# A change to a kernel

A Trainium2 kernel in Tile. Each change is traced through the code before it is run; then its result is given, and at the end why.

## The inputs

From the reference program:

~~~python
D_MODEL = 1024
BATCH = 1
SEQ = 1024
DEPTH = 2
N_A_LAYERS = DEPTH // 2
N_B_LAYERS = DEPTH - N_A_LAYERS
GLA_HEADS = 4
GLA_KEY_DIM = D_MODEL // 2
GLA_VAL_DIM = D_MODEL
GLA_HK = GLA_KEY_DIM // GLA_HEADS
GLA_HV = GLA_VAL_DIM // GLA_HEADS
GLA_GATE_RANK = 16
GLA_GATE_NORM = 16.0
GLA_CHUNK = 64
A_PROJ = 2 * GLA_KEY_DIM + 2 * GLA_VAL_DIM + GLA_GATE_RANK
SWA_HEAD_DIM = 64
SWA_Q_HEADS = D_MODEL // SWA_HEAD_DIM
SWA_GROUP = 8
SWA_KV_HEADS = SWA_Q_HEADS // SWA_GROUP
WINDOW = 128
BLOCK = 128
KV_PROJ = 2 * SWA_KV_HEADS * SWA_HEAD_DIM
REL_BUCKETS = 32
REL_MAX_DIST = 128
D_FF = 4 * D_MODEL
EPS = 1e-6
NEG = -1e30
kernel_name = "yoco_gla_swa_sink_hybrid"
_drawn_inputs = setup_inputs
def setup_inputs(seed: int = 0) -> dict:
    key = jax.random.key(seed)
    ks = jax.random.split(key, 20)
    f32 = jnp.float32
    def w(k, shape, fan_in, scale=1.0):
        return jax.random.normal(k, shape, f32) * (scale * fan_in ** -0.5)
    def gain(k, shape):
        return 1.0 + 0.02 * jax.random.normal(k, shape, f32)
    return {
        "x": jax.random.normal(ks[0], (BATCH, SEQ, D_MODEL), f32),
        "a_w_in": w(ks[1], (N_A_LAYERS, D_MODEL, A_PROJ), D_MODEL),
        "a_w_gk2": w(ks[2], (N_A_LAYERS, GLA_GATE_RANK, GLA_KEY_DIM), GLA_GATE_RANK),
        "a_b_gk": 0.1 * jax.random.normal(ks[3], (N_A_LAYERS, GLA_KEY_DIM), f32),
        "a_onorm": gain(ks[4], (N_A_LAYERS, GLA_HV)),
        "a_w_out": w(ks[5], (N_A_LAYERS, GLA_VAL_DIM, D_MODEL), GLA_VAL_DIM),
        "kv_norm": gain(ks[6], (D_MODEL,)),
        "w_kv": w(ks[7], (D_MODEL, KV_PROJ), D_MODEL),
        "b_w_q": w(ks[8], (N_B_LAYERS, D_MODEL, SWA_Q_HEADS * SWA_HEAD_DIM), D_MODEL),
        "b_sinks": 0.5 * jax.random.normal(ks[9], (N_B_LAYERS, SWA_Q_HEADS), f32),
        "b_w_out": w(ks[10], (N_B_LAYERS, SWA_Q_HEADS * SWA_HEAD_DIM, D_MODEL), D_MODEL),
        "rel_table": 0.5 * jax.random.normal(ks[11], (REL_BUCKETS, SWA_Q_HEADS), f32),
        "ln_mix": gain(ks[12], (DEPTH, D_MODEL)),
        "ln_mlp": gain(ks[13], (DEPTH, D_MODEL)),
        "w_up": w(ks[14], (DEPTH, D_MODEL, D_FF), D_MODEL),
        "w_down": w(ks[15], (DEPTH, D_FF, D_MODEL), D_FF, scale=0.5),
        "ln_final": gain(ks[16], (D_MODEL,)),
    }
def setup_inputs(seed=0):
    import zlib
    import numpy as np
    out = dict(_drawn_inputs(seed))
    spreads = {}
    factors = {'a_onorm': 5.334, 'kv_norm': 8.0, 'b_sinks': 23.581, 'ln_mlp': 3.782, 'ln_final': 8.064}
    for name, (base, spread) in spreads.items():
        noise = np.random.default_rng([zlib.crc32(name.encode()), seed]).standard_normal(out[name].shape)
        drawn = base * np.exp(spread * noise) if base else spread * noise
        out[name] = __import__('jax').numpy.asarray(drawn.astype(out[name].dtype))
    for name, factor in factors.items():
        out[name] = (out[name] * factor).astype(out[name].dtype)
    return out
~~~

## The kernel

This version passes the check below. Parts that the changes do not touch are left out, as marked.

~~~python
import math
from contextlib import ExitStack
import concourse.bass as bass
import concourse.tile as tile
from concourse import mybir
from concourse.masks import make_identity
from concourse._compat import with_exitstack
F32 = mybir.dt.float32
F32R = mybir.dt.float32r
U32 = mybir.dt.uint32
U8 = mybir.dt.uint8
AF = mybir.ActivationFunctionType
ALU = mybir.AluOpType
P = 128
D = 1024
T = 1024
NT = T // P
KD = D // P
HALF = 512
# ... lines 20 to 23 left out
FF = 4096
NF = FF // P
HEADS = 16
HD = 64
# ... lines 28 to 45 left out
):
    nc = tc.nc
    const = ctx.enter_context(tc.tile_pool(name="const", bufs=1))
    raws = ctx.enter_context(tc.tile_pool(name="raws", bufs=3))
    wts = ctx.enter_context(tc.tile_pool(name="wts", bufs=12))
    acts = ctx.enter_context(tc.tile_pool(name="acts", bufs=36))
    stats = ctx.enter_context(tc.tile_pool(name="stats", bufs=24))
    dram = ctx.enter_context(tc.tile_pool(name="dram", bufs=1, space=bass.MemoryType.DRAM))
    psum = ctx.enter_context(tc.tile_pool(name="psum", bufs=2, space=bass.MemoryType.PSUM))
    def raw_block(shape, name):
        return raws.tile(shape, F32, tag="raw", name=name)
    def wt_block(shape, name):
        return wts.tile(shape, F32R, tag="wt", name=name)
    def act_block(shape, name, dt=F32):
        return acts.tile(shape, dt, tag="act", name=name)
    def stat(name, n=8):
        return stats.tile([P, n], F32, tag="stat", name=name)
    def bank(tag, name, shape=None):
        return psum.tile(shape or [P, HALF], F32, tag=tag, name=name)
# ... lines 65 to 69 left out
    def transpose(*args):
        ins = nc.tensor.transpose(*args)
        if pinned["PE"]:
            tc.keep_in_program_order(ins)
    nc.scalar.preload_act_table_set("natural_log_exp_and_others")
    ident = const.tile([P, P], F32, name="ident")
    make_identity(nc, ident)
    def split(src, shape, name, alloc, lo_eng):
        hi = alloc(shape, f"{name}_hi")
        lo = alloc(shape, f"{name}_lo")
        nc.scalar.copy(hi, src)
        lo_eng.tensor_sub(lo, src, hi.bitcast(F32))
        return hi, lo
    def mm3(ps, lhs, rhs, first, last, **kw):
        matmul(ps, lhsT=lhs[0], rhs=rhs[0], start=first, stop=False, **kw)
        matmul(ps, lhsT=lhs[0], rhs=rhs[1], start=False, stop=False, **kw)
        matmul(ps, lhsT=lhs[1], rhs=rhs[0], start=False, stop=last, **kw)
    def rstd_of(ss, n, name):
        v = stat(f"{name}_v", 1)
        r = stat(f"{name}_r", 1)
# ... lines 90 to 94 left out
        nc.vector.tensor_scalar(t, t, -0.5, 1.5, ALU.mult, ALU.add)
        nc.vector.tensor_mul(r, r, t)
        return r
    def gain_rows(vec, name):
        g = act_block([P, D], name)
        nc.sync.dma_start(g, vec.partition_broadcast(P))
# ... lines 101 to 108 stand in the diff
            return self.part(k, half, 0, HALF)
        def tok(self, k, t):
            return self.part(k, t // 4, (t % 4) * P, (t % 4 + 1) * P)
    def scaled(h, gain, name):
        hs = act_block([P, D], f"{name}_hs")
        ss = stat(f"{name}_ss", 1)
        nc.scalar.activation(hs, h, AF.Square, accum_out=ss)
        r = rstd_of(ss, D, name)
        if gain is None:
            nc.gpsimd.tensor_scalar(hs, h, r, 1.0, ALU.mult, ALU.mult)
        else:
            nc.vector.scalar_tensor_tensor(hs, h, r, gain, ALU.mult, ALU.mult)
        return hs
    def norm_tile(hn, t, h, gain, name):
# ... lines 123 to 128 stand in the diff
                k = q * 4 + j
                transpose(ps[:, j * P:(j + 1) * P], hs[:, k * P:(k + 1) * P], ident)
            pv = ps.rearrange("p (k c) -> p k c", k=4)
            for j in range(2):
                src = pv[:, 2 * j:2 * j + 2, :]
                hi = hn.hi[half][2 * q + j][:, :, c:c + P]
                nc.scalar.copy(hi, src)
                nc.vector.tensor_sub(hn.lo[half][2 * q + j][:, :, c:c + P], src, hi.bitcast(F32))
    def load_cols(w, c0, c1, name):
        raw = raw_block([P, KD, c1 - c0], f"{name}_raw")
        nc.sync.dma_start(raw, w[:, c0:c1].rearrange("(k p) c -> p k c", p=P))
        return raw
    def load_rows(w, k, name):
        raw = raw_block([P, D], f"{name}_raw")
        nc.sync.dma_start(raw, w[k * P:(k + 1) * P, :])
        return raw
    def proj_weights(w, name, k0, k1, in_acts):
        parts = []
        for k in range(k0, k1):
            alloc = (lambda s, nm: act_block(s, nm, F32R)) if k in in_acts else wt_block
            parts.append(split(load_rows(w, k, f"{name}{k}"), [P, D], f"{name}{k}", alloc,
# ... lines 150 to 153 left out
    hn = Normed("hna")
    x_in = {}
    def x_load(t, alloc):
        x_in[t] = alloc([P, D], f"x{t}")
        nc.sync.dma_start(x_in[t], xv[t * P:(t + 1) * P, :])
    x_load(0, act_block)
    g_mix0 = gain_rows(ln_mix[0], "g_mix0")
    x_load(1, act_block)
    def x_norm(t):
        norm_tile(hn, t, x_in[t], g_mix0, "na")
# ... lines 164 to 166 left out
    for t in range(2, 4):
        x_load(t, act_block)
    gla_ctx = ExitStack()
    small = gla_ctx.enter_context(tc.tile_pool(name="gla", bufs=3))
    glr_raw = raw_block([P, KD, 16], "glr_raw")
    nc.sync.dma_start(glr_raw, w_in[:, 3072:3088].rearrange("(k p) c -> p k c", p=P))
    glr_w = small.tile([P, KD, 32], F32R, name="glr_w", bufs=1)
    gk2_raw = raw_block([32, 512], "gk2_raw")
# ... lines 175 to 177 left out
    glrT = act_block([P, T], "glrT", F32R)
# ... lines 179 to 182 left out
    not_first = small.tile([P, HALF], U8, name="not_first", bufs=1)
# ... lines 184 to 194 left out
    def glr_part(half, c0, c1):
        ps = bank("x2", f"glr_ps{half}_{c0}")[:32, 0:c1 - c0]
        for k in range(KD):
            hi, lo = hn.part(k, half, c0, c1)
# ... lines 199 to 206 left out
    class Head:
# ... lines 208 to 212 left out
        def decay(self, half):
            h = self.h
            s = slice(half * HALF, (half + 1) * HALF)
            t1, t2, t3 = (e[:, s] for e in self.e)
# ... lines 217 to 241 left out
    def og_split(t, tags=("x2", "x2")):
        ogT = (act_block([P, KD, P], f"ogTh{t}", F32R), act_block([P, KD, P], f"ogTl{t}", F32R))
        for q in range(2):
# ... lines 245 to 249 left out
            hi = ogT[0][:, q * 4:(q + 1) * 4, :]
# ... lines 251 to 255 left out
    def vg_weights(h):
        parts = []
        for q in range(4):
            raw = raw_block([P, 2, 512], f"wvg{h}_{q}_raw")
            rows = w_in[q * 256:(q + 1) * 256, :]
# ... lines 261 to 280 left out
    hs = {t: scaled(x_in[t], g_mix0, f"na{t}") for t in (2, 3)}
    ps_qk = []
    for half in range(2):
        ps_qk.append([bank("mm", f"q0_{half}"), bank("sc", f"k0_{half}")])
        for i in range(2):
            c0, c1 = i * 256, (i + 1) * 256
# ... lines 287 to 304 left out
    for h in range(GLA_HEADS):
# ... lines 306 to 324 left out
        for e, src in enumerate((qtv[:, :, 0, :], q_odd)):
# ... lines 326 to 345 left out
            sg = small.tile([P, 256], F32, tag="s1", name=f"sg{h}_{n}")
# ... lines 347 to 354 left out
        def inner(n, v, sg):
# ... lines 356 to 363 left out
            ah = small.tile([P, 2, P], F32R, tag="at", name=f"ah{h}_{n}", bufs=1)
# ... lines 365 to 372 left out
            if n + 1 < NT:
# ... lines 374 to 382 left out
                nc.scalar.copy(sh[:, 0], s_new)
                nc.vector.tensor_sub(sh[:, 1], s_new, sh[:, 0].bitcast(F32))
                state.update(full=s_new, split=(sh[:, 0], sh[:, 1]))
# ... lines 386 to 391 left out
        kn = [act_block([P, NT, P], f"kn{h}_{i}", F32R) for i in range(2)]
        for q in range(2):
            ps = bank("tp", f"kn{h}_{q}")
            for j in range(4):
                n = q * 4 + j
                transpose(ps[:, j * P:(j + 1) * P], kp[:, n * P:(n + 1) * P], ident)
            ks = slice(q * 4, (q + 1) * 4)
            pv = ps.rearrange("p (k c) -> p k c", k=4)
            nc.scalar.copy(kn[0][:, ks, :], pv)
            nc.vector.tensor_sub(kn[1][:, ks, :], pv, kn[0][:, ks, :].bitcast(F32))
        for n in range(1, NT):
# ... lines 403 to 405 left out
        if h == GLA_HEADS - 1:
            og_first = og_split(0, ("sc", "mm"))
        inner(NT - 1, *prev)
    gla_ctx.close()
    def proj_tile(lhs, wo, h, name, ks):
        ps = [bank(("mm", "sc")[half], f"{name}_{half}") for half in range(2)]
        k0 = ks[0][0]
        for kk in ks:
            for half in range(2):
                s = slice(half * HALF, (half + 1) * HALF)
# ... lines 416 to 418 left out
        for half in range(2):
            s = slice(half * HALF, (half + 1) * HALF)
            nc.vector.tensor_add(h[:, s], h[:, s], ps[half])
    K_ALL = (range(0, 3), range(3, KD))
    class Blocks:
        NAMES = ("b11", "b21", "b22", "t1", "t2", "t3", "t4")
        def __init__(self, name):
            self.name, self.tiles = name, {}
        def alloc(self, op, j):
            self.tiles[op, j] = [act_block([P, 2, HALF], f"{self.name}_{op}{w}{j}", F32R) for w in ("h", "l")]
        def cols(self, op, k):
            return tuple(z[:, k % 2, :] for z in self.tiles[op, k // 2])
        def first_half(self, t, hs):
            if t == 0:
# ... lines 433 to 438 stand in the diff
                for i in range(4):
                    k = q * 4 + i
                    transpose(ps[:, i * P:(i + 1) * P], hs[:, k * P:(k + 1) * P], ident)
                pv = ps.rearrange("p (k c) -> p k c", k=4)
                for j in range(2):
# ... lines 444 to 449 stand in the diff
                for op in ("b22", "t1", "t2", "t3", "t4"):
                    self.alloc(op, j)
# ... lines 452 to 481 stand in the diff
        for t in range(NT):
            if t < len(begun):
                ht = begun[t]
            else:
                ht = act_block([P, D], f"{name}h{t}")
                nc.sync.dma_start(ht, res_of(t))
            lhs = nxt
            if t + 1 < NT:
                nxt = lhs_of(t + 1)
            proj_tile(lhs, wo, ht, f"{name}{t}", K_ALL[1:] if t < len(begun) else K_ALL)
            nc.sync.dma_start(mlp.h_in[t * P:(t + 1) * P, :], ht)
# ... lines 493 to 504 stand in the diff
        PAIRS = NF // 2
        GROUPS = (3, 3, 3, 3, 2, 2)
# ... lines 507 to 525 stand in the diff
            for f in (2 * p, 2 * p + 1):
                r = self.extra([P, KD, P], f"wu{self.layer}_{f}")
# ... lines 528 to 534 stand in the diff
                st["s"] = [raw_block([P, 2, 4, P], f"s{self.layer}_{p}_{i}") for i in range(2)]
                s1, s2, s3, s4 = (z[:, i] for z in st["s"] for i in range(2))
                nc.vector.tensor_add(s1, a21, a22)
                nc.vector.tensor_sub(s2, s1, a11)
                nc.vector.tensor_sub(s3, a11, a21)
                nc.vector.tensor_sub(s4, a12, s2)
            src = {"a11": a11, "a12": a12, "a22": a22}.get(op)
# ... lines 542 to 559 stand in the diff
            self.up_c11(st)
        def up_c1(self, st):
            nc.scalar.copy(st["u"][0][:, 0:HALF], st["x"])
        def up_c11(self, st):
            c11 = st["u"][0][:, 0:HALF]
            nc.vector.tensor_add(c11, c11, st["z"])
        def up(self, p):
            ly = self.layer
            begun = p in self.pairs
# ... lines 569 to 580 stand in the diff
            nc.scalar.copy(u2[:, hi], y)
            self.up_product(x, self.up_op(p, "s2"), "t2", False, False)
            nc.scalar.copy(u1[:, hi], x)
            if not begun:
                st["z"] = bank("x2", f"uz{ly}_{p}")
                self.up_product(st["z"], self.up_op(p, "a12"), "b21", True, True)
                self.up_c11(st)
            self.up_product(x, self.up_op(p, "s3"), "t3", False, False)
            nc.vector.tensor_add(u2[:, hi], u2[:, hi], x)
            self.up_product(y, self.up_op(p, "s4"), "b22", False, True)
            nc.vector.tensor_add(u1[:, hi], u1[:, hi], y)
            self.up_product(x, self.up_op(p, "a22"), "t4", False, True)
# ... lines 593 to 646 stand in the diff
                a, b = pr.ops(prod, alloc)
                mm3(ps, (a[:, 0, s], a[:, 1, s]), (b[:, 0, :], b[:, 1, :]), first and i == 0,
                    i == len(pairs) - 1, skip_group_check=not (first and last))
        def gather(self, j, row, col, ps):
            h = self.hres[row * 4 + j][:, col * HALF:(col + 1) * HALF]
            nc.vector.tensor_add(h, h, ps)
# ... lines 653 to 662 stand in the diff
                pairs = [self.Pair(self, p) for p in range(p0, p0 + n)]
                p0 += n
                if p0 < self.PAIRS:
                    x = [bank(("mm", "sc")[j // 2], f"dx{ly}_{g}_{j}") for j in range(4)]
                    order = (("p1", x, True, (0, 0)), ("p2", z, g == 0, None), ("p6", x, False, (0, 1)),
# ... lines 668 to 680 stand in the diff
                            if to:
                                self.gather(j, *to, b)
                    continue
                before_last()
                made = [0]
                def alloc(s, nm):
                    made[0] += 1
                    return wt_block(s, nm) if made[0] <= 12 else act_block(s, nm, F32R)
                for j in range(4):
# ... lines 690 to 700 stand in the diff
                            finish(j)
                    finish(4 + j)
            self.ctx.close()
        def run(self, finish, before_last):
# ... lines 705 to 711 stand in the diff
        nc.sync.dma_start(oh, one_hot)
        rel = act_block([BUCKETS, HEADS], "rel")
        nc.sync.dma_start(rel, rel_table)
        ps = bank("x2", "band_ps")
        matmul(ps[:HEADS, 0:P], lhsT=rel, rhs=oh, start=True, stop=True)
# ... lines 717 to 724 stand in the diff
    gq = const.tile([P, KD, 1], F32, name="gq")
    nc.sync.dma_start(gq, ln_mix[1].rearrange("(k p o) -> p k o", p=P, o=1), allow_slow_non_contiguous=True)
    gkv = const.tile([P, KD, 1], F32, name="gkv")
    nc.sync.dma_start(gkv, kv_norm.rearrange("(k p o) -> p k o", p=P, o=1), allow_slow_non_contiguous=True)
    sinks = const.tile([P, HEADS, 1], F32, name="sinks")
    nc.sync.dma_start(sinks, b_sinks[0].rearrange("(h o) -> h o", o=1).partition_broadcast(P))
    def gained(w, c0, c1, g, name):
        raw = load_cols(w, c0, c1, name)
        nc.vector.tensor_mul(raw, raw, g.broadcast_to([P, KD, c1 - c0]))
        return split(raw, [P, KD, c1 - c0], name, wt_block, nc.gpsimd)
    def proj_T(w, half, tag, name):
        ps = bank(tag, name)
        for k in range(KD):
            mm3(ps, (w[0][:, k, :], w[1][:, k, :]), hn.cols(k, half), k == 0, k == KD - 1)
        return ps
    kv = {}
    def kv_weights():
        kv["wk"] = gained(w_kv, 0, P, gkv, "wkk")
        kv["wv"] = gained(w_kv, P, 2 * P, gkv, "wkv")
    def kv_tiles():
        kv["k_hi"] = [wt_block([P, T], f"k_hi{g}") for g in range(2)]
        kv["k_lo"] = [wt_block([P, T], f"k_lo{g}") for g in range(2)]
        kv["v_st"] = [wt_block([P, NT, P], f"v_st{g}") for g in range(2)]
        kv["vT"] = act_block([P, T], "vT")
    def k_proj(half):
        s = slice(half * HALF, (half + 1) * HALF)
        ps = proj_T(kv["wk"], half, "mm", f"kT{half}")
        for g in range(2):
            src = ps[g * HD:(g + 1) * HD, :]
            hi, lo = kv["k_hi"][g], kv["k_lo"][g]
            for r in range(2):
                nc.scalar.copy(hi[r * HD:(r + 1) * HD, s], src)
            for r in range(2):
                nc.vector.tensor_sub(lo[r * HD:(r + 1) * HD, s], src, hi[g * HD:(g + 1) * HD, s].bitcast(F32))
    def v_proj(half):
        ps = proj_T(kv["wv"], half, "mm", f"vT{half}")
        nc.scalar.copy(kv["vT"][:, half * HALF:(half + 1) * HALF], ps)
    def v_turn(half):
        pt = bank("tp", f"vt{half}")
        for j in range(4):
            n = half * 4 + j
            transpose(pt[:, j * P:(j + 1) * P], kv["vT"][:, n * P:(n + 1) * P], ident)
        pv = pt.rearrange("p (k c) -> p k c", k=4)
        for g in range(2):
            v = kv["v_st"][g][:, half * 4:(half + 1) * 4, :]
            nc.scalar.copy(v[:, :, 0:HD], pv[:, :, g * HD:(g + 1) * HD])
            nc.vector.tensor_sub(v[:, :, HD:P], pv[:, :, g * HD:(g + 1) * HD], v[:, :, 0:HD].bitcast(F32))
    build_bias()
    hs_c = {}
# ... lines 774 to 783 stand in the diff
    turn_tile(hn, 5, hs_c[5], "nc")
    v_proj(0)
    turn_tile(hn, 6, hs_c[6], "nc")
    turn_tile(hn, 7, hs_c[7], "nc")
    swa_ctx = ExitStack()
    small = swa_ctx.enter_context(tc.tile_pool(name="swa", bufs=4, reuse_waits="tile"))
    k_proj(1)
    v_proj(1)
    oT = [act_block([P, KD, P], f"oT{t}") for t in range(NT)]
    def q_weights(t):
        return gained(b_w_q[0], t * P, (t + 1) * P, gq, f"wbq{t}")
    def q_alloc(t):
        return [act_block([P, T], f"qs{t}_{i}", F32R) for i in range(2)]
    def q_mm(ps, w, half, ks, pin=False):
        for k in ks:
            pinned["PE"] = pin and k == ks[0]
            mm3(ps, (w[0][:, k, :], w[1][:, k, :]), hn.cols(k, half), k == 0, k == KD - 1)
        pinned["PE"] = False
    def q_out(ps, st, half):
        s = slice(half * HALF, (half + 1) * HALF)
        for i in range(2):
            own = slice(i * HD, (i + 1) * HD)
            oth = slice((1 - i) * HD, (2 - i) * HD)
            nc.scalar.copy(st[i][own, s], ps[own, :])
            nc.vector.tensor_sub(st[i][oth, s], ps[own, :], st[i][own, s].bitcast(F32))
    neg_sinks = const.tile([P, HEADS, 1], F32, name="neg_sinks")
    nc.vector.tensor_scalar(neg_sinks, sinks, -1.0, None, ALU.mult)
    UNIT = 2
    STEPS = NT * NT
# ... lines 813 to 816 left out
    def score(s, st, bias):
        t, n = divmod(s, NT)
        g = t // 4
        if s % UNIT == 0:
            u = s // UNIT
            units[u] = {"s": act_block([P, UNIT, 2, 2 * P], f"s{u}")}
            for nm in ("mx", "sm", "nm", "es"):
                units[u][nm] = stat(f"{nm}{u}", 2 * UNIT).rearrange("p (j i) -> p j i", i=2)
        un, j = unit_of(s)
        c0 = P if n == 0 else 0
        ps = bank("sc", f"sc{s}", [P, 2, 2 * P])
        keys = slice((n - 1) * P + c0, (n + 1) * P)
        for i in range(2):
            q = st[i][:, n * P:(n + 1) * P]
            matmul(ps[:, i, c0:], lhsT=q, rhs=kv["k_hi"][g][:, keys], start=True, stop=False)
            matmul(ps[:, i, c0:], lhsT=q, rhs=kv["k_lo"][g][:, keys], start=False, stop=True)
            nc.vector.tensor_tensor_reduce(
                out=un["s"][:, j, i, c0:], in0=ps[:, i, c0:], in1=bias[:, i, c0:], scale=HD ** -0.5,
                scalar=NEG, op0=ALU.add, op1=ALU.max, accum_out=un["mx"][:, j, i:i + 1])
        if j == UNIT - 1:
            ns = neg_sinks[:, 2 * t:2 * t + 2, :].rearrange("p i o -> p o i").broadcast_to([P, UNIT, 2])
            nc.vector.scalar_tensor_tensor(un["nm"], un["mx"], -1.0, ns, ALU.mult, ALU.min)
            nc.vector.tensor_sub(un["es"], un["nm"], ns)
            nc.scalar.activation(un["es"], un["es"], AF.Exp)
    def soft(s):
        un, j = unit_of(s)
        c0 = P if s % NT == 0 else 0
        for i in range(2):
            row = un["s"][:, j, i, c0:]
            nc.scalar.activation(row, row, AF.Exp, bias=un["nm"][:, j, i:i + 1], accum_out=un["sm"][:, j, i:i + 1])
# ... lines 847 to 849 left out
    def weigh(s):
        un, j = unit_of(s)
        c0 = P if s % NT == 0 else 0
# ... lines 853 to 855 left out
    def turn(s):
# ... lines 857 to 864 left out
        src = pt[:, 0:nk].rearrange("p c i q -> p c (i q)")
        nc.scalar.copy(pT[:, 0, 0:nk], src)
        nc.vector.tensor_sub(pT[:, 1, 0:nk], src, pT[:, 0, 0:nk].bitcast(F32))
        p_tiles[s] = pT
    def value(s):
        t, n = divmod(s, NT)
# ... lines 871 to 873 left out
        po = bank("x2", f"av{s}", [P, 2 * P])
        for c in range(nk):
            for w in range(2):
                matmul(po, lhsT=kv["v_st"][g][:, n - c, :], rhs=pT[:, w, c, :],
                                 start=(c == 0 and w == 0), stop=(c == nk - 1 and w == 1))
        tmp = small.tile([HD, 2 * P], F32, tag="s1", name=f"avl{s}")
        nc.scalar.copy(tmp, po[HD:P, :])
        for i in range(2):
            nc.vector.tensor_add(oT[n][i * HD:(i + 1) * HD, t, :], po[0:HD, i * P:(i + 1) * P], tmp[:, i * P:(i + 1) * P])
    qw = {0: q_weights(0)}
    q_cur = q_alloc(0)
    for half in range(2):
        ps = bank("mm", f"qT0_{half}")
        q_mm(ps, qw[0], half, range(KD))
# ... lines 888 to 894 left out
    bias = None
# ... lines 896 to 900 left out
    def begin_out(t, k):
        if k == 0:
            ht = act_block([P, D], f"boh{t}")
            nc.sync.dma_start(ht, h_d[t * P:(t + 1) * P, :])
            begun.append(ht)
            hl = wt_block([P, 2, 3, P], f"oTa{t}")
            nc.scalar.copy(hl[:, 0], oT[t][:, 0:3, :])
            nc.gpsimd.tensor_sub(hl[:, 1], oT[t][:, 0:3, :], hl[:, 0].bitcast(F32))
            ahead[t] = hl, [bank("mm", f"boa{t}_{half}") for half in range(2)]
        hl, ps = ahead[t]
        for half in range(2):
            s = slice(half * HALF, (half + 1) * HALF)
# ... lines 913 to 915 left out
            if k == 2:
                nc.vector.tensor_add(begun[t][:, s], begun[t][:, s], ps[half])
    L_SOFT, L_WEIGH, L_TURN, L_VALUE = 2, 4, 5, 6
    for s in range(STEPS + L_VALUE):
        if s < STEPS:
# ... lines 921 to 927 stand in the diff
                k = len(wo)
                wo += proj_weights(b_w_out[0], "bwo", k, k + 1, ())
            if n == W_AT and t + 2 < NT:
                qw[t + 2] = q_weights(t + 2)
            score(s, q_cur, bias)
# ... lines 933 to 938 left out
        if s < STEPS and t + 1 < NT:
            half, q = divmod(n, 4)
            if q == 0:
                q_ps = bank("mm", f"qT{t + 1}_{half}")
# ... lines 943 to 945 left out
        f = s - (STEPS - NT)
# ... lines 947 to 950 left out
        if s < STEPS and n == NT - 1:
            q_cur = q_nxt
    swa_ctx.close()
    wo += proj_weights(b_w_out[0], "bwo", len(wo), KD, (6, 7))
    g_mlp1 = gain_rows(ln_mlp[1], "g_mlp1")
    mlp1 = Mlp(1)
    def o_split(t):
        k0 = 3 if t < AHEAD else 0
        return split(oT[t][:, k0:, :], [P, KD - k0, P], f"oTs{t}", lambda s, nm: act_block(s, nm, F32R), nc.gpsimd)
    mix_out(o_split(0), o_split, wo, lambda t: h_d[t * P:(t + 1) * P, :], g_mlp1, "bo", mlp1, begun)
    g_fin = []
    halves = [slice(0, HALF), slice(HALF, D)]
    def finish1(t):
        h = mlp1.hres[t]
        y = act_block([P, D], f"y{t}")
        ss = stat(f"fin{t}_ss", 2)
        for i, s in enumerate(halves):
            nc.scalar.activation(y[:, s], h[:, s], AF.Square, accum_out=ss[:, i:i + 1])
        for i, s in enumerate(halves):
            nc.vector.tensor_mul(y[:, s], h[:, s], g_fin[0][:, s])
        tot = stat(f"fin{t}_tot", 1)
        nc.vector.tensor_add(tot, ss[:, 0:1], ss[:, 1:2])
        r = rstd_of(tot, D, f"fin{t}")
        nc.vector.tensor_scalar(y[:, halves[0]], y[:, halves[0]], r, None, ALU.mult)
        nc.scalar.activation(y[:, halves[1]], y[:, halves[1]], AF.Copy, scale=r)
        for s in halves:
            nc.sync.dma_start(out[0, t * P:(t + 1) * P, s], y[:, s])
    mlp1.run(finish1, lambda: g_fin.append(gain_rows(ln_final, "g_fin")))
_INS = ["x", "a_w_in", "a_w_gk2", "a_b_gk", "a_onorm", "a_w_out", "kv_norm", "w_kv", "b_w_q", "b_sinks",
        "b_w_out", "rel_table", "ln_mix", "ln_mlp", "w_up", "w_down", "ln_final"]
_OUTS = [((1, 1024, 1024), "float32")]
def kernel(**inputs):
    import numpy as _np
    import concourse.bacc as _bacc
    import concourse.tile as _tile
    from concourse import mybir as _mybir
# ... lines 987 to 989 left out
    for name in _INS + ["one_hot"]:
        a = bucket_one_hot() if name == "one_hot" else _np.ascontiguousarray(inputs[name])
        arrays[f"in_{name}_dram"] = a
        args.append(nc.dram_tensor(f"in_{name}_dram", a.shape, _mybir.dt.from_np(a.dtype), kind="ExternalInput").ap())
    for i, (shape, dtype) in enumerate(_OUTS):
        dt = _mybir.dt.from_np(_np.dtype(dtype))
        args.append(nc.dram_tensor(f"out_{i}_dram", shape, dt, kind="ExternalOutput").ap())
# ... lines 997 to 1001 left out
~~~

## The check

Each version is built for the chip and then run in the instruction-level simulator with its race detector on. The run must end, and the outputs must be finite and agree with the reference within bounds. A version can fail by a data race, a semaphore race, a deadlock, NaN or inf, wrong values, a read of memory that it has not written, or a refusal by the build. The simulator fills memory that was never written with NaN and refuses most reads of bytes that still belong to an earlier tile. Tile gives a tile its slot at its first write; tiles of one tag take their slots in the order in which the code first writes them, while other ready work may be reordered; a deadlock over slots is found when the kernel is built.

## Change 1, to the kernel above

~~~diff
--- before.py
+++ after.py
@@ -101,8 +101,11 @@
         return g
     class Normed:
         def __init__(self, name):
-            self.hi, self.lo = ([[act_block([P, 2, HALF], f"{name}_{w}{i}_{j}", F32R) for j in range(KD // 2)]
-                                 for i in range(2)] for w in ("hi", "lo"))
+            self.name, self.hi, self.lo = name, {}, {}
+        def alloc(self, half):
+            if half not in self.hi:
+                for w, z in (("hi", self.hi), ("lo", self.lo)):
+                    z[half] = [act_block([P, 2, HALF], f"{self.name}_{w}{half}_{j}", F32R) for j in range(KD // 2)]
         def part(self, k, half, c0, c1):
             return tuple(z[half][k // 2][:, k % 2, c0:c1] for z in (self.hi, self.lo))
         def cols(self, k, half):
@@ -123,6 +126,7 @@
         turn_tile(hn, t, scaled(h, gain, f"{name}{t}"), name)
     def turn_tile(hn, t, hs, name):
         half, c = t // 4, (t % 4) * P
+        hn.alloc(half)
         for q in range(2):
             ps = bank("tp", f"{name}{t}_tp{q}")
             for j in range(4):
@@ -433,6 +437,7 @@
                 for op in ("b11", "b21"):
                     for j in range(2):
                         self.alloc(op, j)
+                self.raw = [act_block([P, 2, HALF], f"{self.name}_r{j}") for j in range(2)]
             s = slice(t * P, (t + 1) * P)
             for q, op in enumerate(("b11", "b21")):
                 ps = bank("tp", f"{self.name}{t}_tp{q}")
@@ -444,6 +449,8 @@
                     hi, lo = self.tiles[op, j]
                     src = pv[:, 2 * j:2 * j + 2, :]
                     nc.scalar.copy(hi[:, :, s], src)
+                    if q == 0:
+                        nc.scalar.copy(self.raw[j][:, :, s], src)
                     nc.vector.tensor_sub(lo[:, :, s], src, hi[:, :, s].bitcast(F32))
         def second_half(self, i, j, hs):
             if i == 0:
@@ -452,30 +459,36 @@
             c = slice(i * 256, (i + 1) * 256)
             pq = []
             for q in range(2):
-                ps = bank("tp", f"{self.name}b{i}{j}_tp{q}", [P, 2, 2, P])
+                ps = bank(("tp", "sc")[q], f"{self.name}b{i}{j}_tp{q}", [P, 2, 2, P])
                 for a in range(2):
                     k = 4 * q + 2 * j + a
                     for t in range(2):
-                        transpose(ps[:, a, t, :], hs[2 * i + t][:, k * P:(k + 1) * P], ident)
+                        transpose(ps[:, a, t, :], hs[4 + 2 * i + t][:, k * P:(k + 1) * P], ident)
                 pq.append(ps.rearrange("p a t c -> p a (t c)"))
-            p12, p22 = pq
-            hi, lo = ([self.tiles[op, j][w][:, :, c] for op in self.NAMES] for w in range(2))
-            h11, l11, h21, l21 = (z.bitcast(F32) for z in (hi[0], lo[0], hi[1], lo[1]))
-            ta = raw_block([P, 2, 2, 256], f"{self.name}ta{i}{j}")
-            tb = raw_block([P, 2, 2, 256], f"{self.name}tb{i}{j}")
-            t1, t2, t3, t4 = ta[:, 0], ta[:, 1], tb[:, 0], tb[:, 1]
-            nc.vector.tensor_sub(t1, p12, h11)
-            nc.scalar.copy(t3, p12)
-            nc.scalar.copy(hi[2], p22)
-            nc.vector.tensor_sub(t1, t1, l11)
-            nc.vector.tensor_sub(t2, p22, t1)
-            nc.vector.tensor_sub(t3, p22, t3)
-            nc.vector.tensor_sub(lo[2], p22, hi[2].bitcast(F32))
-            nc.gpsimd.tensor_sub(t4, h21, t2)
-            nc.gpsimd.tensor_add(t4, t4, l21)
-            for n, z in enumerate((t1, t2, t3, t4)):
-                nc.scalar.copy(hi[3 + n], z)
-                (nc.vector if n == 3 else nc.gpsimd).tensor_sub(lo[3 + n], z, hi[3 + n].bitcast(F32))
+            p1, p2 = pq
+            (_, h21, h22, h1, h2, h3, h4), (_, l21, l22, l1, l2, l3, l4) = (
+                [self.tiles[op, j][w][:, :, c] for op in self.NAMES] for w in range(2))
+            r11 = self.raw[j][:, :, c]
+            tmp = raw_block([P, 2, 2, 256], f"{self.name}ta{i}{j}")
+            b12, t1 = tmp[:, 0], tmp[:, 1]
+            v = nc.vector
+            nc.scalar.copy(b12, p1)
+            nc.scalar.copy(h22, p2)
+            v.tensor_sub(p1, p1, r11)
+            v.tensor_sub(l22, p2, h22.bitcast(F32))
+            v.tensor_sub(p2, p2, b12)
+            nc.scalar.copy(h3, p2)
+            nc.scalar.copy(t1, p1)
+            nc.scalar.copy(h1, p1)
+            v.tensor_sub(l3, p2, h3.bitcast(F32))
+            v.tensor_add(p2, p2, r11)
+            nc.gpsimd.tensor_sub(l1, t1, h1.bitcast(F32))
+            nc.scalar.copy(h2, p2)
+            v.tensor_sub(l2, p2, h2.bitcast(F32))
+            v.tensor_sub(p2, h21.bitcast(F32), p2)
+            v.tensor_add(p2, p2, l21.bitcast(F32))
+            nc.scalar.copy(h4, p2)
+            v.tensor_sub(l4, p2, h4.bitcast(F32))
     def mix_out(first, lhs_of, wo, res_of, gain, name, mlp, begun=()):
         nxt = first
         hs = {}
@@ -493,12 +506,13 @@
             hs[t] = scaled(ht, gain, f"{name}n{t}")
             if 0 < t <= NT // 2:
                 mlp.blocks.first_half(t - 1, hs.pop(t - 1))
-        hs = [hs[t] for t in range(NT // 2, NT)]
-        mlp.up_begin(0)
-        mlp.blocks.second_half(0, 0, hs)
+            if t == 6:
+                mlp.blocks.second_half(0, 0, hs)
+        mlp.up_begin(0, "mm")
         mlp.blocks.second_half(1, 0, hs)
-        mlp.up_begin(1)
+        mlp.up_begin(1, "mm")
         mlp.blocks.second_half(0, 1, hs)
+        mlp.up_begin(2, "x2")
         mlp.blocks.second_half(1, 1, hs)
     wo += proj_weights(a_w_out[0], "wo", 3, KD, (KD - 1,))
     class Mlp:
@@ -507,19 +521,18 @@
         def __init__(self, layer):
             self.layer = layer
             self.h_in = dram.tile([T, D], F32, name=f"hm{layer}")
-            self.u = dram.tile([FF, T], F32, name=f"u{layer}")
+            self.u_ops = dram.tile([self.PAIRS, 3, P, 2, HALF], F32, name=f"uo{layer}")
+            self.u_sums = dram.tile([self.PAIRS, 2, P, 2, HALF], F32, name=f"us{layer}")
             self.blocks = Blocks(f"hb{layer}")
             self.pairs = {}
             self.ctx = ExitStack()
             self.more = self.ctx.enter_context(tc.tile_pool(name=f"mlp{layer}", bufs=4, reuse_waits="tile"))
         def extra(self, shape, name):
             return self.more.tile(shape, F32, tag="more", name=name)
-        def lo_engine(self):
-            return nc.gpsimd
-        def op_split(self, src, shape, name, alloc, lo_eng):
+        def op_split(self, src, shape, name, alloc):
             op = alloc([P, 2] + shape, name)
             nc.scalar.copy(op[:, 0], src)
-            lo_eng.tensor_sub(op[:, 1], src, op[:, 0].bitcast(F32))
+            nc.vector.tensor_sub(op[:, 1], src, op[:, 0].bitcast(F32))
             return op
         def up_load(self, p):
             raw = []
@@ -528,7 +541,7 @@
                 nc.sync.dma_start(r, w_up[self.layer][:, f * P:(f + 1) * P].rearrange("(k p) c -> p k c", p=P))
                 raw.append(r)
             return raw
-        def up_op(self, p, op, alloc=None):
+        def up_op(self, p, op):
             st = self.pairs[p]
             (a11, a12), (a21, a22) = ((r[:, 0:4, :], r[:, 4:8, :]) for r in st["raw"])
             if op == "s1":
@@ -542,18 +555,17 @@
             if src is None:
                 n = int(op[1]) - 1
                 src = st["s"][n // 2][:, n % 2]
-            return self.op_split(src, [4, P], f"{op}_{self.layer}_{p}", alloc or wt_block, nc.gpsimd)
+            return self.op_split(src, [4, P], f"{op}_{self.layer}_{p}", wt_block)
         def up_product(self, ps, a, op, first, last):
             for k in range(4):
                 mm3(ps, (a[:, 0, k, :], a[:, 1, k, :]), self.blocks.cols(op, k), first and k == 0, k == 3,
                     skip_group_check=not (first and last))
-        def up_begin(self, p):
+        def up_begin(self, p, tag):
             ly = self.layer
             st = self.pairs[p] = {"raw": self.up_load(p)}
-            alloc = lambda s, nm: act_block(s, nm, F32R)
-            ops = [self.up_op(p, op, alloc) for op in ("a11", "a12")]
-            st["x"], st["z"] = bank("mm", f"ux{ly}_{p}"), bank("x2", f"uz{ly}_{p}")
-            st["u"] = [act_block([P, T], f"u{ly}_{p}_{i}") for i in range(2)]
+            ops = [self.up_op(p, op) for op in ("a11", "a12")]
+            st["x"], st["z"] = bank(tag, f"ux{ly}_{p}"), bank("x2", f"uz{ly}_{p}")
+            st["u"] = [act_block([P, T], f"u{ly}_{p}_0")]
             self.up_product(st["x"], ops[0], "b11", True, False)
             self.up_c1(st)
             self.up_product(st["z"], ops[1], "b21", True, True)
@@ -569,12 +581,13 @@
             if not begun:
                 st = self.pairs[p] = {"raw": self.up_load(p)}
                 a11 = self.up_op(p, "a11")
-                st["u"] = [act_block([P, T], f"u{ly}_{p}_{i}") for i in range(2)]
+                st["u"] = [act_block([P, T], f"u{ly}_{p}_0")]
                 st["x"] = bank("mm", f"ux{ly}_{p}")
                 self.up_product(st["x"], a11, "b11", True, False)
                 self.up_c1(st)
             st = self.pairs[p]
             lo, hi = slice(0, HALF), slice(HALF, T)
+            st["u"].append(act_block([P, T], f"u{ly}_{p}_1"))
             u1, u2 = st["u"]
             x, y = st["x"], bank("sc", f"uy{ly}_{p}")
             self.up_product(y, self.up_op(p, "s1"), "t1", True, False)
@@ -593,54 +606,62 @@
             nc.scalar.activation(u2[:, lo], x, AF.Relu)
             nc.vector.tensor_scalar(u2[:, hi], u2[:, hi], 0.0, None, ALU.max)
             nc.vector.tensor_scalar(u1, u1, 0.0, None, ALU.max)
-            for i, u in enumerate((u1, u2)):
+            for u in (u1, u2):
                 nc.scalar.activation(u, u, AF.Square)
-                f = 2 * p + i
-                nc.sync.dma_start(self.u[f * P:(f + 1) * P, :], u)
+            a11, a21, a12, a22 = (u[:, z] for u in (u1, u2) for z in (lo, hi))
+            for i, src in enumerate((a11, a12, a22)):
+                op = self.op_split(src, [HALF], f"uo{ly}_{p}_{i}", lambda s, nm: act_block(s, nm, F32R))
+                nc.sync.dma_start(self.u_ops[p, i], op.bitcast(F32))
+            sums = [act_block([P, 2, HALF], f"us{ly}_{p}_{i}") for i in range(2)]
+            s1, s2, s3, s4 = (z[:, i] for z in sums for i in range(2))
+            nc.vector.tensor_add(s1, a21, a22)
+            nc.vector.tensor_sub(s2, s1, a11)
+            nc.sync.dma_start(self.u_sums[p, 0], sums[0])
+            nc.vector.tensor_sub(s3, a11, a21)
+            nc.vector.tensor_sub(s4, a12, s2)
+            nc.sync.dma_start(self.u_sums[p, 1], sums[1])
             del self.pairs[p]
         PRODUCTS = {"p1": ("a11", "b11"), "p2": ("a12", "b21"), "p3": ("s4", "b22"), "p4": ("a22", "t4"),
                     "p5": ("s1", "t1"), "p6": ("s2", "t2"), "p7": ("s3", "t3")}
         class Pair:
             def __init__(self, mlp, p):
-                ly = mlp.layer
-                self.mlp, self.p, self.made = mlp, p, {}
-                self.n = 0
-                lo, hi = slice(0, HALF), slice(HALF, T)
-                u, w = [], []
-                for f in (2 * p, 2 * p + 1):
-                    r = act_block([P, T], f"du{ly}_{f}")
-                    nc.sync.dma_start(r, mlp.u[f * P:(f + 1) * P, :])
-                    u.append(r)
-                for f in (2 * p, 2 * p + 1):
-                    r = act_block([P, D], f"dw{ly}_{f}")
-                    nc.sync.dma_start(r, w_down[ly][f * P:(f + 1) * P, :])
-                    w.append(r)
-                self.src = {"a11": u[0][:, lo], "a21": u[0][:, hi], "a12": u[1][:, lo], "a22": u[1][:, hi],
-                            "b11": w[0][:, lo], "b12": w[0][:, hi], "b21": w[1][:, lo], "b22": w[1][:, hi]}
+                self.mlp, self.p, self.src, self.made = mlp, p, {}, {}
+            def sums_of_u(self, i):
+                r = act_block([P, 2, HALF], f"ds{self.mlp.layer}_{self.p}_{i}")
+                nc.sync.dma_start(r, self.mlp.u_sums[self.p, i])
+                for k in range(2):
+                    self.src[f"s{2 * i + k + 1}"] = r[:, k]
+            def rows(self, i):
+                ly, f = self.mlp.layer, 2 * self.p + i
+                r = act_block([P, D], f"dw{ly}_{f}")
+                nc.sync.dma_start(r, w_down[ly][f * P:(f + 1) * P, :])
+                self.src[f"b{i + 1}1"], self.src[f"b{i + 1}2"] = r[:, 0:HALF], r[:, HALF:D]
             def sums(self):
-                z, ly, p = self.src, self.mlp.layer, self.p
-                s = raw_block([P, 2, HALF], f"ds{ly}_{p}")
-                t = self.mlp.extra([P, 2, HALF], f"dt{ly}_{p}")
-                z["s1"], z["s2"], z["t1"], z["t2"] = s[:, 0], s[:, 1], t[:, 0], t[:, 1]
-                z["s3"], z["s4"], z["t3"], z["t4"] = z["a21"], z["a12"], z["b12"], z["b21"]
+                z = self.src
+                t = self.mlp.extra([P, 2, HALF], f"dt{self.mlp.layer}_{self.p}")
+                z["t1"], z["t2"], z["t3"], z["t4"] = t[:, 0], t[:, 1], z["b12"], z["b21"]
                 v = nc.vector
-                v.tensor_add(z["s1"], z["a21"], z["a22"])
                 v.tensor_sub(z["t1"], z["b12"], z["b11"])
-                v.tensor_sub(z["s2"], z["s1"], z["a11"])
                 v.tensor_sub(z["t2"], z["b22"], z["t1"])
-                v.tensor_sub(z["s3"], z["a11"], z["a21"])
                 v.tensor_sub(z["t3"], z["b22"], z["b12"])
-                v.tensor_sub(z["s4"], z["a12"], z["s2"])
                 v.tensor_sub(z["t4"], z["b21"], z["t2"])
+            def op(self, op, alloc):
+                if op not in self.made:
+                    name = f"d{op}_{self.mlp.layer}_{self.p}"
+                    if op[0] == "a":
+                        self.made[op] = r = act_block([P, 2, HALF], name, F32R)
+                        nc.sync.dma_start(r.bitcast(F32), self.mlp.u_ops[self.p, ("a11", "a12", "a22").index(op)])
+                    else:
+                        if op in ("b11", "b21"):
+                            self.rows(int(op[1]) - 1)
+                        elif op[0] == "s" and op not in self.src:
+                            self.sums_of_u((int(op[1]) - 1) // 2)
+                        elif op == "t2":
+                            self.sums()
+                        self.made[op] = self.mlp.op_split(self.src[op], [HALF], name, alloc)
+                return self.made[op]
             def ops(self, prod, alloc):
-                if prod not in self.made:
-                    out = []
-                    for op in self.mlp.PRODUCTS[prod]:
-                        self.n += 1
-                        eng = nc.vector if self.n % 7 == 0 else nc.gpsimd
-                        out.append(self.mlp.op_split(self.src[op], [HALF], f"d{op}_{self.mlp.layer}_{self.p}", alloc, eng))
-                    self.made[prod] = out
-                return self.made[prod]
+                return [self.op(op, alloc) for op in self.mlp.PRODUCTS[prod]]
         def down_product(self, ps, pairs, prod, j, alloc, first, last):
             s = slice(j * P, (j + 1) * P)
             for i, pr in enumerate(pairs):
@@ -653,10 +674,6 @@
         def down(self, finish, before_last):
             ly = self.layer
             self.hres = []
-            for t in range(NT):
-                h = act_block([P, D], f"hr{ly}_{t}")
-                nc.sync.dma_start(h, self.h_in[t * P:(t + 1) * P, :])
-                self.hres.append(h)
             z = [bank(("tp", "x2")[j // 2], f"dz{ly}_{j}") for j in range(4)]
             p0 = 0
             for g, n in enumerate(self.GROUPS):
@@ -668,13 +685,15 @@
                              ("p7", x, False, (1, 1)), ("p4", x, False, (1, 0)), ("p5", None, True, (1, 1)),
                              ("p3", None, False, (0, 1)))
                     for prod, banks, first, to in order:
-                        if prod == "p6":
-                            for pr in pairs:
-                                pr.sums()
                         if prod == "p5":
                             x = [bank(("mm", "sc")[j // 2], f"dy{ly}_{g}_{j}") for j in range(4)]
                         for pr in pairs:
                             pr.ops(prod, wt_block)
+                        if g == 0 and prod in ("p1", "p2"):
+                            for t in range(len(self.hres), len(self.hres) + 4):
+                                h = act_block([P, D], f"hr{ly}_{t}")
+                                nc.sync.dma_start(h, self.h_in[t * P:(t + 1) * P, :])
+                                self.hres.append(h)
                         for j in range(4):
                             b = (banks or x)[j]
                             self.down_product(b, pairs, prod, j, wt_block, first, prod in ("p4", "p3"))
@@ -690,11 +709,8 @@
                     x = bank("mm", f"ex{ly}_{j}")
                     y = bank("sc", f"ey{ly}_{j}")
                     for prod, b, first, to in (("p1", x, True, (0, 0)), ("p2", z[j], False, (0, 0)),
-                                               ("p5", y, True, (1, 1)), ("p6", x, False, (0, 1)), ("p3", y, False, (0, 1)),
+                                               ("p6", x, False, (0, 1)), ("p5", y, True, (1, 1)), ("p3", y, False, (0, 1)),
                                                ("p7", x, False, (1, 1)), ("p4", x, False, (1, 0))):
-                        if prod == "p5" and j == 0:
-                            for pr in pairs:
-                                pr.sums()
                         self.down_product(b, pairs, prod, j, alloc, first, prod in ("p2", "p4", "p3"))
                         self.gather(j, *to, b)
                         if prod == "p3":
@@ -705,7 +721,7 @@
             for p in range(self.PAIRS):
                 self.up(p)
             self.down(finish, before_last)
-    bias_d = dram.tile([HEADS, P, 2 * P], F32, name="bias_d")
+    band_d = dram.tile([HEADS, 3 * P], F32, name="band_d")
     h_d = dram.tile([T, D], F32, name="h_d")
     def build_bias():
         oh = act_block([BUCKETS, P], "oh")
@@ -717,8 +733,7 @@
         band = act_block([HEADS, 3 * P], "band")
         nc.vector.memset(band, 8.0 * NEG)
         nc.vector.tensor_scalar(band[:, P:2 * P], ps[:HEADS, 0:P], 8.0, None, ALU.mult)
-        for i in range(P):
-            nc.sync.dma_start(bias_d[:, i, :], band[:, P - 1 - i:3 * P - 1 - i])
+        nc.sync.dma_start(band_d, band)
     g_mlp0 = gain_rows(ln_mlp[0], "g_mlp0")
     mlp = Mlp(0)
     mix_out(og_first, og_split, wo, lambda t: xv[t * P:(t + 1) * P, :], g_mlp0, "op", mlp)
@@ -774,10 +789,12 @@
     def finish0(t):
         nc.sync.dma_start(h_d[t * P:(t + 1) * P, :], mlp.hres[t])
         hs_c[t] = scaled(mlp.hres[t], None, f"nc{t}")
+        if 2 < t < 4:
+            for i in range(t):
+                turn_tile(hn, i, hs_c[i], "nc")
+    hn = Normed("hnc")
     mlp.run(finish0, kv_weights)
-    hn = Normed("hnc")
-    for t in range(NT // 2):
-        turn_tile(hn, t, hs_c[t], "nc")
+    turn_tile(hn, 3, hs_c[3], "nc")
     kv_tiles()
     k_proj(0)
     turn_tile(hn, 4, hs_c[4], "nc")
@@ -921,7 +938,9 @@
             t, n = divmod(s, NT)
             if n == 0:
                 bias = small.tile([P, 2, 2 * P], F32, tag="bias", name=f"bias{t}", bufs=2)
-                nc.sync.dma_start(bias, bias_d[2 * t:2 * t + 2].rearrange("h i j -> i h j"))
+                rows = bass.AP(tensor=band_d.tensor, offset=band_d.offset + 2 * t * 3 * P + P - 1,
+                               ap=[[-1, P], [3 * P, 2], [1, 2 * P]])
+                nc.sync.dma_start(bias, rows)
                 if t + 1 < NT:
                     q_nxt = q_alloc(t + 1)
             if s >= STEPS - 14 and n in (2, 4) or s == STEPS - 6:
~~~

### Trace

1. Hunks in order.
- `Normed`: `act` tiles are allocated per half by `alloc(half)`, called from `turn_tile`.
- `first_half`: two new `act` tiles `self.raw[j]`, with a ScalarE copy from the `tp` bank when q == 0.
- `second_half`: banks `tp` and `sc`, index `hs[4 + 2*i + t]`, VectorE in place on PSUM, one `raw` tile.
- `mix_out`: `hs` stays a dict, `second_half(0,0)` at t == 6, and a third `up_begin(2, "x2")`.
- `Mlp`: DRAM `u_ops` and `u_sums` replace `u`; `op_split` low part on VectorE; `up_begin` operands in `wt`; `u[1]` allocated later.
- `up` tail: splits and sums of u go to DRAM.
- `Pair`: lazy loads; `a` operands come by DMA into an F32R tile through `r.bitcast(F32)`.
- `down`: `hres` loaded after the operands of p1 and of p2 in group 0, four tiles each; last group runs p6 before p5.
- Bias: `band_d` [16, 384], one store, read by a hand-built pattern with step -1.
- `finish0`: turns tiles 0 to 2 at t == 3; `hn` rebound before `mlp.run`.

2. `second_half` algebra. After `p1 -= r11`, p1 = b12 - b11 = t1. Then p2 = b22 - b12 = t3, taken into `h3` and `l3`. Adding r11 gives b22 - b12 + b11 = t2, the old `p22 - t1`. Then `h21 - p2 + l21` = b21 - t2 = t4. `h22` and `l22` are taken before p2 changes. All four match the old values.

3. Operands there. Each VectorE instruction has one PSUM tensor input (`p1` or `p2`) and one SBUF input, and PSUM writes are fp32. The Trainium skill, page "PSUM — Partial Sum Buffer", allows one PSUM tensor input and 4-byte writes. The GpSimd `tensor_sub(l1, t1, h1)` reads only SBUF, since `t1 = tmp[:, 1]`. ScalarE and VectorE accesses to one bank belong to one tile, and Tile serialises them.

4. Indices in `mix_out`. `hs.pop(t - 1)` runs for t = 1 to 4 and removes keys 0 to 3. At t = 6, `second_half(0,0)` reads `hs[4]` and `hs[5]`, both made. i = 1 reads `hs[6]` and `hs[7]` after the loop. `self.raw[j]` columns 0:512 are written by `first_half(0..3)`, the last at t = 4, before the first read.

5. PSUM slots, two per tag. `up_begin(0,"mm")` and `up_begin(1,"mm")` hold both `mm` slots; each `z` in `x2` is freed by `up_c11`. `up_begin(2,"x2")` holds x in one `x2` slot and z briefly in the other. `second_half(1,1)` uses `tp` and `sc` only. `up(0)` to `up(2)` are begun and need only `sc`. `up(3)` needs `mm`, freed after `up(0)`, and `x2` for z, with one slot free. Does another `first_mm` clear x's bits? Live tiles have separate banks, so none does.

6. `act` slots, 36. After `second_half(0,0)`: b11 and b21 take 8, `raw` 2, five ops times hi and lo for one j take 10, and the other j adds 10, so 30 for blocks. `hs[4..7]` add 4 and three `u` tiles add 3. At `second_half(0,1)`: 28 block tiles, 2 raw, 4 hs, 2 u gives 36, but `raw[0]` is released after `second_half(1,0)`, so 35. `hs[4]` and `hs[5]` are then released before u of pair 2. The allocation loop stands at lines 450 to 451, yet slots come at first write. In `up(0)`: 28 blocks, 3 + 1 u, leaving 4 for three ops and two sums; the ops free after their stores. It fits narrowly.

7. `Pair.op` order, middle groups: p1 loads a11 and `rows(0)` (b11, b12); p2 loads a12 and `rows(1)`; p6 loads s1, s2, then `t2` calls `sums()`. b21 was split at p2 before `t4` overwrites it, and t1, t2 read b12 before `t3` overwrites it. p7 loads s3, s4; p3 splits b22, which is untouched. In the last group the reorder makes `t2` come before `t1`, so `self.src["t1"]` exists. x at p6 holds p1 + p6 and is added to (0,1), as before. `hres` has 4 tiles after p1's operands and 8 after p2's, ahead of `gather` with `row * 4 + j`.

8. DRAM round trip. `u_ops[p, i]` and `u_sums[p, i]` are pool tiles written for p = 0 to 15 in `up`, before `down` reads. `sums[0]` is stored after s1 and s2 are written, and s4 only reads s2.

9. The load `nc.sync.dma_start(r.bitcast(F32), u_ops[...])`. Is it a cast on the SP queue? The Trainium skill, page "DMA: Bandwidth & Descriptors", says a float32r destination always casts and casts are SWDGE only. Both sides here are viewed as F32, so the DMA is a plain copy and legal on SP. The tile is then read as F32R by `mm3`. Every other F32R operand in the printed kernel is written by an engine under the F32R type. The bytes are already rounded values, so the numbers agree. Whether the build demands an F32R-typed producer, the Trainium skill does not say; this stays an open risk.

10. Bias values. For partition i, head h, column j the element is offset 2t·384 + 127 - i + 384h + j, which is band[2t+h, 127 - i + j], as the old store wrote. At t = 0, i = 127, j = 0 the offset is 0. At t = 7, h = 1, i = 0, j = 255 it is 15·384 + 382 = 6142, below 6144. All of `band` is written by the memset, so it is in bounds and defined.

11. Bias legality and order. The pattern is on the DRAM side, with step -1 on its outermost dim of 128; the last dim is contiguous, 256 runs in all, and a source may repeat elements. On a negative outer step in a DMA the Trainium skill does not say. The AP names `band_d.tensor`, the tensor the store writes, which is what ties the read to the store; without that tracking nothing printed orders the two directly, although the whole first MLP lies between them.

12. `finish0`. In the last group `finish(j)` follows p3 and `finish(4 + j)` ends each j, so calls run 0, 4, 1, 5, 2, 6, 3, 7; `hs_c[0..2]` exist at t = 3. `turn_tile` then needs `tp` banks: `z[0]` and `z[1]` hold `tp` and are freed after p2 of j = 0 and 1. `hn` was already bound to "hnc". It adds 8 `act` tiles beside 8 `hres`, 7 `hs_c` and the cached operands of two pairs: per pair 3 a-operands and 11 splits, 12 of the 22 splits in `wt`, so 16 in `act`. At p3 of j = 3, only p7 and p4 operands remain live, 8 at most, and early `hres` are freed. The total is under 36.

13. Weighing. Values, indices and slot counts close on printed lines. No certain fault is found. Two new operand forms remain that the build could refuse: the bias pattern `[[-1, P], ...]`, with a backward step on the dim that maps to partitions, and the F32R matmul operand written through an F32 view. The riskiest access is the bias read, closed in range by offsets 0 to 6142 and in order by naming `band_d.tensor`. The forecast is a pass, with build refusal as the main alternative.

Verdict before the run: it passes the check (chance of passing: 52 in 100).

### Result

The version deadlocked.

~~~text
DeadlockException: Deadlock detected!
Tile wbq3_raw_10173 (needed by I-10174, InstDMACopy from kernel.py::143) is waiting for a slot of tag 'raw' of pool 'raws' (bufs=3); all of that tag's slots are held by wbq0_raw_9777, wbq1_raw_9862, wbq2_raw_9908.
Tile ex0_2_9320 (needed by I-9322, InstMatmult from kernel.py::67) is waiting for a slot of tag 'mm' of pool 'psum' (bufs=2); all of that tag's slots are held by ex0_0_9058, ex0_1_9241.
Tile ds1_0_15_9144 (needed by I-9145, InstTensorCopy from kernel.py::534) is waiting for a slot of tag 'wt' of pool 'wts' (bufs=12); all of that tag's slots are held by db11_0_14_9064, db11_0_15_9074, ds1_0_14_9135, ds2_0_14_9104, ds2_0_15_9120, dt1_0_14_9138, dt2_0_14_9112, dt2_0_15_9128, wkk_hi_9047, wkk_lo_9048, wkv_hi_9054, wkv_lo_9055.
Tile ey0_2_9321 (needed by I-9343, InstMatmult from kernel.py::67) is waiting for a slot of tag 'sc' of pool 'psum' (bufs=2); all of that tag's slots are held by ey0_0_9059, ey0_1_9242.
If the tiles on a line above must be live at the same time, raise bufs= for their tag or give some of them another tag.
  line 1016, in kernel: with _tile.TileContext(nc, schedule_with_timeline_sim=True) as tc:
~~~

## Trying a fix

The `wt` line of the message decides. At `ds1_0_15` all 12 slots are held: 4 by the `wkk` and `wkv` tiles of `kv_weights`, kept for `k_proj` and `v_proj`, and 8 by operands of the last group. Those 8 serve every `j`, but `j` = 2 waits for `mm` and `sc` banks that `j` = 0 and 1 hold. Only the p2 operands can free early, since their `z` banks exist. Before the change the first 12 splits included 4 for p2, leaving 8. Loading `a11` and `a12` by DMA and moving p6 before p5 makes them `b11`, `b21`, `s2`, `t2`, `s1`, `t1` for two pairs. Only two are for p2, so 10 remain, and 10 + 4 exceeds 12. `raw` waits behind this. The limit must be 10, sending `s1` and `t1` of pair 15 to `act`; more `wt` buffers would cost space.

~~~diff
--- before.py
+++ after.py
@@ -705,5 +705,5 @@
                 def alloc(s, nm):
                     made[0] += 1
-                    return wt_block(s, nm) if made[0] <= 12 else act_block(s, nm, F32R)
+                    return wt_block(s, nm) if made[0] <= 10 else act_block(s, nm, F32R)
                 for j in range(4):
                     x = bank("mm", f"ex{ly}_{j}")
~~~

Ten `wt` splits less the two early `b21` ones leave 8, which with the 4 kv tiles fill exactly 12. `act` then keeps 12 splits and 4 `a` operands, 8 `hres` or `hs_c` tiles with one in passing, and 8 of `hn`: 33 of 36. Sources are mostly gone by then. The second layer holds no kv weights there. A slot shortage in the second layer, or the backward bias read, may still show. A pass is more likely than not. Chance of passing: 66 in 100.

The patched version was refused by the build.

~~~text
ValueError: I-9870: neuron-cc cannot compile the DMA traced at kernel.py:943. Its source access pattern on band_d_3640 is [[-1, 128], [384, 2], [1, 256]] ([step, count] in elements, after Bass reshaped it to match the other side), starting at element 127. Dim 0 has a step of -1, and only a later dim may step backwards through DRAM. Issue one DMA for each step of dim 0, or copy in forward order and reorder afterwards (a matmul with a flipped identity reverses the partitions of finite values).
  line 1018, in kernel: r = _run(nc, [arrays], core_ids=[0])
~~~

### A second try, on top of the first

The deadlock is gone: the build now gets past scheduling and stops at an operand fault that it hid. The message names `band_d`, steps [-1, 128], [384, 2], [1, 256], start 127. That is `rows` at t = 0, `P - 1` = 127, set off by the change's hand-built pattern, as step 13 of the trace feared. Dim 0 of the pattern walks the 128 partitions of `bias`, so there the backward step cannot move to a later dim. A DRAM destination has no such tie: with heads outermost the pattern is [384, 16], [-1, 128], [1, 256], dim 0 forward. One DRAM to DRAM copy in `build_bias` fills `bias_d`, and each load reads it forward as before the change. This keeps one store of `band`, where undoing the lines would bring back 128. No other printed pattern steps backwards.

~~~diff
--- before.py
+++ after.py
@@ -723,4 +723,5 @@
             self.down(finish, before_last)
     band_d = dram.tile([HEADS, 3 * P], F32, name="band_d")
+    bias_d = dram.tile([HEADS, P, 2 * P], F32, name="bias_d")
     h_d = dram.tile([T, D], F32, name="h_d")
     def build_bias():
@@ -735,4 +736,7 @@
         nc.vector.tensor_scalar(band[:, P:2 * P], ps[:HEADS, 0:P], 8.0, None, ALU.mult)
         nc.sync.dma_start(band_d, band)
+        rows = bass.AP(tensor=band_d.tensor, offset=band_d.offset + P - 1,
+                       ap=[[3 * P, HEADS], [-1, P], [1, 2 * P]])
+        nc.sync.dma_start(bias_d, rows)
     g_mlp0 = gain_rows(ln_mlp[0], "g_mlp0")
     mlp = Mlp(0)
@@ -939,7 +943,5 @@
             if n == 0:
                 bias = small.tile([P, 2, 2 * P], F32, tag="bias", name=f"bias{t}", bufs=2)
-                rows = bass.AP(tensor=band_d.tensor, offset=band_d.offset + 2 * t * 3 * P + P - 1,
-                               ap=[[-1, P], [3 * P, 2], [1, 2 * P]])
-                nc.sync.dma_start(bias, rows)
+                nc.sync.dma_start(bias, bias_d[2 * t:2 * t + 2].rearrange("h i j -> i h j"))
                 if t + 1 < NT:
                     q_nxt = q_alloc(t + 1)
~~~

The only backward step is now on dim 1. Element (h, i, j) is at 384h + 127 - i + j, from 0 to 6142, inside the 6144 of `band_d`, so `bias_d` holds the old values. The copy moves 2048 runs of 256 elements and takes no SBUF or PSUM slot. The risk is the order of the copy after the store, which rests on Tile seeing `band_d.tensor`, and a fault in the DMA round trip of u that has not yet run. A pass is likely. Chance of passing: 79 in 100.

The patched version passed the check.

The run confirms both patches together; the patched version was not run on a chip. The patch cures both faults for the check. It gives up the direct read of `band_d`: `bias_d` comes back, filled by one copy. "The limit must be 10" claims too much: at 10 the tag is full, so a lower limit frees more, and holding `wkk` or `wkv` outside `wt` is another place to mend. No run tested the bias hunk alone.

## Why change 1 failed

The rule comes from the message and the code: tag `wt` has `bufs=12`, and a tile holds its slot until its last reader. Before the change, the `a` operands also counted towards `made[0] <= 12`, and that spent four places on p2 splits that free early.

The second rule comes from the second message: in a DRAM access pattern only a later dim may step backwards. Before the change each store sliced `band` forward in SBUF and `bias_d` was read forward, so no pattern stepped back.

On a chip. The build stops while the instructions are being ordered, so no program exists and nothing reaches a chip.

The trace in hindsight. Step 12 wrote "12 of the 22 splits in `wt`, so 16 in `act`" and summed only `act`. It left out the tiles that already sat in `wt`. The printed `mlp.run(finish0, kv_weights)`, `before_last()` just ahead of `alloc`, and `split(..., wt_block, nc.gpsimd)` in `gained` show them, but no step visited them. Step 1 noted that `a` operands come by DMA, but not that this changes which tiles the limit counts. Step 13's "slot counts close on printed lines" was therefore false.

The `act` sum in step 12 does not list the `dw` and `sums_of_u` source tiles, four per pair, but the splits that read them are all made in j = 0, so this does not falsify its sum at p3 of j = 3.

Step 7 wrote that "t1, t2 read b12". Only `t1` does: `v.tensor_sub(z["t2"], z["b22"], z["t1"])` does not read `b12`. The slip changes nothing, since `t1` is still made before `t3` overwrites `b12`.

Of the two risks named in step 13, the load through `r.bitcast(F32)` stands in the patched version, which passed. The backward step of the bias read was a real fault. The deadlock hid it at first, and the build refused it once scheduling went through. Step 10 rightly found the values in range, but range does not make a pattern legal.

To carry over. When a change alters which operands pass through a counting allocator such as `made[0] <= 12`, list the tiles that now land in that tag, with their last readers. Add those that a callback like `before_last` already holds there, and compare the sum with `bufs`. For a hand-built DRAM pattern, check the sign of the step on dim 0 as well as the range.
